# A change to a kernel

A Trainium2 kernel in raw Bass for eight cores. Each change is traced through the code before it is run; then its result is given, and at the end why.

## The inputs

From the reference program:

~~~python
D_MODEL = 2048
BATCH = 1
SEQ = 512
DEPTH = 1
D_MIX = D_MODEL
D_ATTN = D_MIX // 2
D_CONV = D_MIX - D_ATTN
ATTN_HEAD_DIM = 64
ATTN_VALUE_DIM = 2 * ATTN_HEAD_DIM
N_ATTN_HEADS = D_ATTN // ATTN_VALUE_DIM
QK_COLS = N_ATTN_HEADS * 2 * ATTN_HEAD_DIM
V_COLS = N_ATTN_HEADS * ATTN_VALUE_DIM
GLU_COLS = 2 * D_CONV
D_IN_PROJ = 2 * QK_COLS + V_COLS + GLU_COLS
CONV_WIDTH = 31
QUERY_BLOCK = 128
REL_BUCKETS = 32
REL_MAX_EXACT = REL_BUCKETS // 2
REL_MAX_DISTANCE = 128
PEER_HEADS = 8
PEER_N_KEYS = 128
PEER_N_EXPERTS = PEER_N_KEYS * PEER_N_KEYS
PEER_KEY_DIM = 256
PEER_HALF_DIM = PEER_KEY_DIM // 2
PEER_TOPK = 16
PEER_TOKEN_BLOCK = 128
LN_EPS = 1e-5
DEEPNORM_ALPHA = (2.0 * DEPTH) ** 0.25
DEEPNORM_BETA = (8.0 * DEPTH) ** -0.25
kernel_name = "hybrid_diffattn_conformer_peer_deepnorm"
_drawn_inputs = setup_inputs
def setup_inputs(seed: int = 0) -> dict:
    key = jax.random.key(seed)
    ks = jax.random.split(key, 24)
    f32 = jnp.float32
    nrm = lambda k, shape: jax.random.normal(k, shape, f32)
    L = DEPTH
    return {
        "x": nrm(ks[0], (BATCH, SEQ, D_MODEL)),
        "w_in": nrm(ks[1], (L, D_MODEL, D_IN_PROJ)) * D_MODEL ** -0.5,
        "b_glu": 0.02 * nrm(ks[2], (L, GLU_COLS)),
        "conv_w": nrm(ks[3], (L, CONV_WIDTH, D_CONV)) * CONV_WIDTH ** -0.5,
        "conv_b": 0.02 * nrm(ks[4], (L, D_CONV)),
        "conv_ln_g": 1.0 + 0.02 * nrm(ks[5], (L, D_CONV)),
        "conv_ln_b": 0.02 * nrm(ks[6], (L, D_CONV)),
        "lambda_q1": 0.1 * nrm(ks[7], (L, ATTN_HEAD_DIM)),
        "lambda_k1": 0.1 * nrm(ks[8], (L, ATTN_HEAD_DIM)),
        "lambda_q2": 0.1 * nrm(ks[9], (L, ATTN_HEAD_DIM)),
        "lambda_k2": 0.1 * nrm(ks[10], (L, ATTN_HEAD_DIM)),
        "subln_g": 1.0 + 0.02 * nrm(ks[11], (L, ATTN_VALUE_DIM)),
        "rel_bias": 0.1 * nrm(ks[12], (REL_BUCKETS, N_ATTN_HEADS)),
        "w_out": nrm(ks[13], (L, D_MIX, D_MODEL)) * (D_MIX ** -0.5) * DEEPNORM_BETA,
        "ln1_g": 1.0 + 0.02 * nrm(ks[14], (L, D_MODEL)),
        "ln1_b": 0.02 * nrm(ks[15], (L, D_MODEL)),
        "peer_wq": nrm(ks[16], (L, D_MODEL, PEER_HEADS * PEER_KEY_DIM)) * D_MODEL ** -0.5,
        "peer_keys": nrm(ks[17], (L, PEER_HEADS, 2, PEER_N_KEYS, PEER_HALF_DIM)) * PEER_HALF_DIM ** -0.5,
        "peer_u": nrm(ks[18], (L, PEER_N_EXPERTS, D_MODEL)) * D_MODEL ** -0.5,
        "peer_v": nrm(ks[19], (L, PEER_N_EXPERTS, D_MODEL)) * DEEPNORM_BETA,
        "ln2_g": 1.0 + 0.02 * nrm(ks[20], (L, D_MODEL)),
        "ln2_b": 0.02 * nrm(ks[21], (L, D_MODEL)),
    }
def setup_inputs(seed=0):
    import zlib
    import numpy as np
    out = dict(_drawn_inputs(seed))
    spreads = {}
    factors = {'b_glu': 2.91,
     'conv_ln_g': 2.832,
     'conv_ln_b': 3.117,
     'lambda_q2': 3.453,
     'lambda_k2': 5.172,
     'ln2_g': 8.247,
     'ln2_b': 7.945,
     'lambda_q1': 3.561,
     'lambda_k1': 4.627,
     'subln_g': 2.932}
    for name, (base, spread) in spreads.items():
        noise = np.random.default_rng([zlib.crc32(name.encode()), seed]).standard_normal(out[name].shape)
        drawn = base * np.exp(spread * noise) if base else spread * noise
        out[name] = __import__('jax').numpy.asarray(drawn.astype(out[name].dtype))
    for name, factor in factors.items():
        out[name] = (out[name] * factor).astype(out[name].dtype)
    return out
~~~

## The kernel

This version passes the check below. Parts that the changes do not touch are left out, as marked.

~~~python
import math
from contextlib import ExitStack
import numpy as np
import concourse.bass as bass
from concourse import mybir
from concourse.alu_op_type import AluOpType as ALU
F32 = mybir.dt.float32
F32R = mybir.dt.float32r
U32 = mybir.dt.uint32
ACT = mybir.ActivationFunctionType
AX_X = mybir.AxisListType.X
CORES = 8
P = 128
T = 512
OWN = T // CORES
D = 2048
KT = D // P
CB = 512
HEADS = 8
DH = 64
DC = 1024
CT = DC // P
TAPS = 31
HALO = TAPS - 1
CONV_T = HALO + OWN
CH_PAR = TAPS + 5
# ... lines 27 to 32 left out
EPS = 1e-5
# ... lines 34 to 37 left out
QK_COLS = HEADS * 2 * DH
V_COL0 = 2 * QK_COLS
GLU_COL0 = V_COL0 + HEADS * 2 * DH
# ... lines 41 to 43 left out
LK, UK = 4, 2
RAW_SLOTS = 6
HI_SLOTS = 6
KEY_SLOTS = 4
SLOT_BYTES = LK * 512 * 4
# ... lines 49 to 60 stand in the diff
    return LOADS[u // 2], 2 * LOADS[:u // 2].count(LOADS[u // 2]) + u % 2
U_WQ = at("W", 0)
WIDE = [u for u in range(UNITS) if unit(u)[0] in "GKX"]
# ... lines 64 to 68 left out
GLU_T_BANKS = (6, 7)
Q_BANKS = (4, 5)
QT_BANKS = (6, 4)
# ... lines 72 to 78 stand in the diff
LN_BANK = 7
QP_BANKS = (0, 1)
SC_BANKS = (6, 7)
# ... lines 82 to 85 left out
LAST_REST = ("G", 20)
TAIL_AT = ("G", 0)
# ... lines 88 to 108 left out
def follow(kind, n):
    v = at(kind, n)
    w = wide_before(v) + HI_SLOTS
    return WIDE[w] if w < len(WIDE) else max(v, WIDE[-1])
FREE_AT = ([-1, -3, -1] + [-2] * (RAW_SLOTS - 3) + [at("K", 12 + n // 2) for n in range(KEY_SLOTS)]
           + [at("O", 0)] + [at("O", 3)] * 3 + [at("O", 7)] + [at("K", 14)] * LATE_KEY_SLOTS + [at("X", 7)] * 2)
# ... lines 115 to 120 left out
    before = [max((k for k in range(l) if slots[k] == slots[l]), default=None) for l in range(len(slots))]
# ... lines 122 to 133 left out
    def wait(self, behind=0):
        if self.total > behind:
            self.eng.wait_ge(self.sem, self.total - behind)
def layer(nc, first_rows, x_tailT, x_restT, x_loads, x_own, par, lam_rows, weights, rel_bias_t,
# ... lines 138 to 141 left out
    def place(name, shape, dt, at=None):
        size = (int(np.prod(shape[1:])) * 4 + 31) // 32 * 32
        if at is None:
            at = top[0]
# ... lines 146 to 163 left out
    mixT = place("mixT", [P, KT, OWN], F32, X_TAIL)[0]
# ... lines 165 to 174 left out
    pad_s = pars[:, CT * CH_PAR + HALO + 1:CT * CH_PAR + HALO + 1 + T]
    ident = fixed("ident", [P, P], F32)
    alpha_id = fixed("alpha_id", [OWN, P], F32)
# ... lines 178 to 188 left out
    ms = fixed("ms", [P, HEADS // 2], F32)
# ... lines 190 to 228 left out
    sq_junk, e_ = place("sq_junk", [P, HEADS // 2, P], F32, HI + UK * CB * 4)[0::2]
# ... lines 230 to 263 left out
    with ctx:
        psum = ctx.enter_context(nc.psum_tensor("psum", [P, 8, CB], F32))
# ... lines 266 to 276 left out
        unit_used = sem("unit_used")
# ... lines 278 to 283 left out
        kT_ok, kT_late = sem("kT_ok"), sem("kT_late")
# ... lines 285 to 290 left out
        mix_conv, mix_attn = sem("mix_conv"), sem("mix_attn")
# ... lines 292 to 295 left out
        ms_ok, ms_std, ms_rec, attn_ok, attn_t = (sem(n) for n in (
# ... lines 297 to 299 left out
        ln_in, ln_stat, ln_halves, ln_step = sem("ln_in"), sem("ln_stat"), sem("ln_halves"), sem("ln_step")
# ... lines 301 to 331 left out
        def _(sp):
# ... lines 333 to 336 left out
            def load(l):
                s = slot_of[l]
                if load_before[l] is not None:
                    sp.wait_ge(unit_used, 2 * load_before[l] + 2)
                elif homes[s] == MISC:
                    sp.wait_ge(cl_mul, 1)
                elif homes[s] == EX:
                    sp.wait_ge(p_ps, HEADS)
                elif s in STAGE_SLOTS:
                    sp.wait_ge(stage_lo, 2 + UK * STAGE_SLOTS.index(s))
                    sp.wait_ge(stage_own, STAGE_SLOTS.index(s) + 1)
                elif s >= RAW_SLOTS:
                    sp.wait_ge(unit_used, FREE_AT[s] + 1)
# ... lines 350 to 368 left out
        def _(pool):
# ... lines 370 to 378 left out
            for half in range(2):
                nc.gpsimd.affine_select(out=pair_sum[:, :], in_=pair_sum[:, :], compare_op=ALU.not_equal, fill=1.0,
                                        base=-half * OWN, pattern=[[-1, OWN]], channel_multiplier=1).then_inc(consts, 1)
                pool.wait_ge(consts, 6 + half)
            def mask_bias(h):
                pool.wait_ge(bias_in[h % 2], 16 * (h // 2 + 1))
                b = bias_t[0:OWN, h % 2, :]
                nc.gpsimd.tensor_tensor(bias_t[OWN:P, h % 2, :], b, pad_s[0:OWN, :], ALU.add).then_inc(bias_ok, 1)
                pool.wait_ge(bias_ok, 2 * h + 1)
                nc.gpsimd.tensor_tensor(b, b, pad_s[0:OWN, :], ALU.add).then_inc(bias_ok, 1)
            def pick_rows():
                pool.wait_ge(unit_used, at("X", 5) + 1)
                pool.wait_ge(consts, 7)
                nc.gpsimd.tensor_copy(row_pick[:, :, :], ident[0:GB_ROWS, 0:GB_ROWS].unsqueeze(2).broadcast_to([GB_ROWS, GB_ROWS, OWN])).then_inc(pick_ok, 1)
            def last_columns():
# ... lines 394 to 396 left out
                nc.gpsimd.tensor_tensor(y[:, cols], y[:, cols], gb2[:, 0, cols], ALU.mult).then_inc(y_zg, 1)
                pool.wait_ge(y_zg, 1)
                nc.gpsimd.tensor_tensor(y[:, cols], y[:, cols], gb2[:, 1, cols], ALU.add).then_inc(y_pool, 1)
            def gather(table, slots, arrived, j):
                s = j % len(slots)
                if j < len(slots):
                    pool.wait_ge(unit_used, 2 * max(l for l in range(UNITS // 2) if slot_of[l] == slots[s]) + 2)
# ... lines 404 to 442 left out
        def _(act):
            def stage_high(kts):
                for kt in kts:
                    nc.scalar.activation(actT[:, kt, 0, :], stage_x(kt), ACT.Copy).then_inc(stage_hi, 1)
            def high(u):
# ... lines 448 to 462 left out
                if n >= HI_SLOTS:
                    act.wait_ge(unit_used, WIDE[n - HI_SLOTS] + 1)
# ... lines 465 to 473 left out
            def keep_keys(n, heads):
                act.wait_ge(unit_used, at("K", n) + 1)
                for h in heads:
                    nc.scalar.activation(kT[:, h, :], psum[:, K_BANKS[h % 4], :], ACT.Copy).then_inc(kT_ok, 1)
            def keep_glu(i, part):
                act.wait_ge(unit_used, at("G", (2 * i + part + 1) * BLOCK_UNITS - 1) + 1)
                if i:
                    act.wait_ge(glu_t, part + 1)
                nc.scalar.activation(glu_raw[:, part, :], psum[0:CONV_T, GLU_BANKS[2 * i + part], :], ACT.Copy).then_inc(glu_out, 1)
            def gate_sigmoid(i):
# ... lines 484 to 487 left out
                for c in range(4):
                    nc.scalar.activation(glu_sg[:, c, :], psum[:, GLU_T_BANKS[i], c * CONV_T:(c + 1) * CONV_T], ACT.Sigmoid,
                                         bias=chan[:, 4 * i + c, TAPS + 4:TAPS + 5]).then_inc(gate_sig, 1)
            def keep_queries(b):
                act.wait_ge(unit_used, at("Q", b * BLOCK_UNITS + BLOCK_UNITS - 1) + 1)
                if b:
                    act.wait_ge(q_t, 1)
                nc.scalar.activation(qs[:, :], psum[:, Q_BANKS[b], :], ACT.Copy, scale=DH ** -0.5).then_inc(qs_ok, 1)
            def conv_mean():
                act.wait_ge(cl_sum, 1)
                nc.scalar.activation(conv_mu[:, :], psum[:, CONV_BANK, 0:OWN], ACT.Copy, scale=1.0 / DC).then_inc(cl_mu, 1)
            def conv_squares():
                act.wait_ge(cl_sub, 1)
                nc.scalar.activation(conv_sq[:, :, :], conv_y[:, :, :], ACT.Square).then_inc(cl_sq, 1)
            def conv_deviation():
                act.wait_ge(cl_sum, 2)
                nc.scalar.activation(conv_std[:, :], psum[:, CONV_BANK, 0:OWN], ACT.Sqrt, scale=1.0 / DC, bias=EPS).then_inc(cl_std, 1)
            def conv_swish():
                act.wait_ge(cl_mul, 1)
                for ct in range(CT):
                    nc.scalar.activation(mixT[:, CT + ct, :], conv_y[:, ct, :], ACT.Silu, scale=chan[:, ct, TAPS + 1:TAPS + 2],
                                         bias=chan[:, ct, TAPS + 2:TAPS + 3]).then_inc(mix_conv, 1)
# ... lines 510 to 514 left out
            def first_biases():
# ... lines 516 to 518 left out
            def exps(h):
                act.wait_ge(at_max, h + 1)
                nc.scalar.activation(ex[:, h % 2, :], ex[:, h % 2, :], ACT.Exp, bias=neg_max[:, h:h + 1],
                                     accum_out=esum[:, h:h + 1]).then_inc(at_exp, 1)
                if h + 2 < HEADS:
# ... lines 524 to 528 left out
            def keep_px(n):
                b, c = divmod(n, 4)
                if c < 3:
                    act.wait_ge(px_ps, 3 * b + c + 1)
                else:
                    act.wait_ge(unit_used, at("X", 2 * b + 1) + 1)
# ... lines 535 to 552 stand in the diff
                act.dma_start(x1[:, HALF:D], x_own).then_inc(own_in, 16)
            def load_norm_rows():
                act.wait_ge(unit_used, at("X", 5) + 1)
                act.dma_start(gb_rows_s[:, :], gb_rows).then_inc(gb_in, 16)
            def keep_last_norm():
                act.wait_ge(gb2_ps, 4)
                for part in range(2):
                    for b in range(2):
                        nc.scalar.activation(gb2[:, part, b * CB:(b + 1) * CB], psum[:, GB2_BANKS[part][b], :], ACT.Copy).then_inc(gb2_ok, 1)
            def load_sub_keys():
                act.wait_ge(unit_used, at("V", KT - 1) + 1)
                act.dma_start(keysT[:, :, :], keys_t).then_inc(keys_in, 16)
            def first_deviation():
                act.wait_ge(ln_square, 1)
                nc.scalar.activation(ln_rstd[:, :], ln_var[:, :], ACT.Sqrt, bias=EPS).then_inc(ln_std, 1)
            def last_norm():
                act.wait_ge(y_var, 1)
                nc.scalar.activation(y_own[2][:, :], y_own[1][:, :], ACT.Sqrt, bias=EPS).then_inc(y_std, 1)
                act.wait_ge(y_shift, 1)
                act.wait_ge(gelu_ok, SLOTS)
                cols = slice(LAST_CUTS[2], HALF)
                nc.scalar.activation(y[:, cols], psum[:, ACC[1], LAST_CUTS[2] - CB:HALF - CB], ACT.Identity,
                                     scale=y_own[2][:, :], bias=y_own[3][:, :]).then_inc(y_z, 1)
# ... lines 576 to 587 left out
            def keep_queries2(g):
                act.wait_ge(unit_used, U_WQ + (g + 1) * BLOCK_UNITS)
# ... lines 590 to 601 left out
            def then(kind, n, task, *args):
                after[at(kind, n)].append(lambda: task(*args))
            def when_used(kind, n, task, *args):
                after[follow(kind, n)].append(lambda: task(*args))
            then("G", 1, load_parameters)
# ... lines 607 to 614 stand in the diff
            then("K", 7, keep_glu, 1, 1)
            then("K", 7, keep_queries, 0)
            then("K", 7, keep_keys, 7, range(0, 4))
# ... lines 618 to 639 left out
            for n in range(KT):
                then("X", min(n // 4 * 2 + 3, 7), keep_px, n)
                if n == 7:
# ... lines 643 to 651 stand in the diff
            for g in range(3):
                then("W", (9, 21, 29)[g], keep_queries2, g)
            then("W", 10, x1_copy)
            then("W", 12, gate_exp, 0)
# ... lines 656 to 670 left out
            nc.scalar.activation(ms[:, 1:2], ms[:, 0:1], ACT.Sqrt)
# ... lines 672 to 674 left out
        def _(pe):
            def parts(u):
                return hi[:, wide_before(u) % HI_SLOTS, :, :], unit_low(u)
            def key_unit(u, r):
                w = parts(u)
                for kk in range(UK):
                    kt = r * UK + kk
                    if kt < STAGED:
                        pe.wait_ge(stage_lo, kt + 1)
# ... lines 684 to 688 left out
                    for c in range(4):
                        for n, (wi, ai) in enumerate(PRODUCTS):
                            last = nc.tensor.matmul(psum[:, K_BANKS[c], :], w[wi][:, kk, c * P:(c + 1) * P], actT[:, kt, ai, :],
                                                    start=(kt == 0 and n == 0), stop=(kt == KT - 1 and n == 2))
                last.then_inc(unit_used, 1)
            def key_pair_unit(u, pair, r):
                w = [p.rearrange("p j (h c) -> p (j h) c", h=2) for p in parts(u)]
                for kk in range(2 * UK):
                    kt = r * 2 * UK + kk
                    for c in range(2):
                        if kt == 0:
                            pe.wait_ge(kT_ok, 2 * pair + c + 1)
                        for n, (wi, ai) in enumerate(PRODUCTS):
                            last = nc.tensor.matmul(psum[:, K_BANKS[2 * pair + c], :], w[wi][:, kk, c * P:(c + 1) * P], actT[:, kt, ai, :],
                                                    start=(kt == 0 and n == 0), stop=(kt == KT - 1 and n == 2))
                last.then_inc(unit_used, 1)
            def glu_unit(u, b, r):
                w = parts(u)
                for kk in range(UK):
                    kt = r * UK + kk
                    if kt == STAGED:
                        pe.wait_ge(tail_lo, 1)
                    if b >= 2 and kt == 0:
                        pe.wait_ge(glu_out, b - 1)
                    for n, (wi, ai) in enumerate(PRODUCTS):
                        last = nc.tensor.matmul(psum[0:CONV_T, GLU_BANKS[b], :], actT[:, kt, ai, T - CONV_T:T], w[wi][:, kk, :],
                                                start=(kt == 0 and n == 0), stop=(kt == KT - 1 and n == 2))
                last.then_inc(unit_used, 1)
            def own_unit(u, kt0, bank, lhs, first, end):
# ... lines 718 to 722 left out
                last.then_inc(unit_used, 1)
            def query_unit(u, b, r):
# ... lines 725 to 729 left out
                own_unit(u, r * UK, Q_BANKS[b], lambda kt: x_tail[:, kt, TAIL - OWN:TAIL], r == 0, r == BLOCK_UNITS - 1)
            def map_unit(u, b, r):
                if r % 2 == 0:
                    return
                if b == 0:
                    pe.wait_ge(p_lo, HEADS)
                for c in range(4):
# ... lines 737 to 740 left out
                    for kk in range(LK):
                        v = u - 1 + kk // UK
                        wide = (hi[:, wide_before(v) % HI_SLOTS, kk % UK, c * P:(c + 1) * P], unit_low(v)[:, kk % UK, c * P:(c + 1) * P])
                        for m, (wi, ai) in enumerate(PRODUCTS):
                            last = nc.tensor.matmul(psum[:, bank, :], wide[wi], (pT_hi, pT_lo)[ai][:, kk, :],
                                                    start=(kk == 0 and m == 0), stop=(kk == LK - 1 and m == 2))
                            if c == 3 and m == 2 and kk % UK == UK - 1:
                                last.then_inc(unit_used, 1)
                    if c < 3:
                        last.then_inc(px_ps, 1)
# ... lines 751 to 760 stand in the diff
                    kt = r * UK + kk
                    if b == 0:
# ... lines 763 to 771 stand in the diff
                l = u * UK // LK
# ... lines 773 to 780 stand in the diff
                                            start=(part == 0 and r == 0), stop=(part == 1 and r == CT - 1))
                last.then_inc(unit_used, 1)
            def wq_unit(u, i, r):
                if i == 0:
                    pe.wait_ge(x1T_ok, r // 4 + 1)
                own_unit(u, query_tile(r), ACC[i], lambda kt: x1T[:, kt, :], r == 0, r == BLOCK_UNITS - 1)
            def glu_transposes(i, part):
                pe.wait_ge(glu_out, 2 * i + part + 1)
                if part:
                    pe.wait_ge(gate_sig, 4 * i + 4)
                for c in range(4):
                    last = nc.tensor.transpose(psum[:, GLU_T_BANKS[i], c * CONV_T:(c + 1) * CONV_T],
                                               glu_raw[:, part, c * P:(c + 1) * P], ident[0:CONV_T, 0:CONV_T])
# ... lines 794 to 804 left out
            def logits(h):
# ... lines 806 to 811 left out
                else:
                    pe.wait_ge(kT_late, h - 5)
                nc.tensor.matmul(psum[:, LOGIT_BANK, :], qblk[:, h, :], kT[:, h, :], start=True, stop=True).then_inc(logit_ok, 1)
            def turn_maps(h):
# ... lines 816 to 818 left out
                else:
                    pe.wait_ge(conv_in_ok, 2)
                for k in range(T // P):
# ... lines 822 to 830 stand in the diff
                for _ in range(n):
                    nc.tensor.matmul(psum[:, bank, 0:P], ones[:, :], ones[:, :], start=True, stop=True)
            def norm_rows(row, bank):
# ... lines 834 to 836 left out
            def first_norm_rows(part):
                pe.wait_ge(gb_in, 16)
                pe.wait_ge(pick_ok, 1)
                for b in range(2):
                    norm_rows(4 * part + 2 * b, GB1_BANKS[part][b]).then_inc(gb1_ok, 1)
            def last_norm_rows():
                for part in range(2):
                    for b in range(2):
                        norm_rows(8 + 4 * part + 2 * b, GB2_BANKS[part][b]).then_inc(gb2_ps, 1)
# ... lines 846 to 857 left out
            def scores(g):
# ... lines 859 to 866 left out
                for r in range(4):
                    half, sub = divmod(r, 2)
                    head = half * PH // 2 + g
                    last = nc.tensor.matmul(psum[half * OWN:(half + 1) * OWN, SC_BANKS[g % 2], (g // 2 * 2 + sub) * NK:(g // 2 * 2 + sub + 1) * NK],
                                            qpT[:, g % 2, r, :], keysT[:, 2 * head + sub, :], start=True, stop=True)
                last.then_inc(sc_ps, 1)
# ... lines 873 to 879 stand in the diff
            then("K", 7, turn_queries, 0)
            then("K", 8, logits, 0)
# ... lines 882 to 894 left out
            then("K", 15, turn_maps, 5)
            then("K", 15, logits, 6)
# ... lines 897 to 908 stand in the diff
            then("W", 28, scores, 2)
            pe.wait_ge(consts, 2)
            keep_clock(20, GLU_BANKS[0])
            pe.wait_ge(consts, 7)
            for u in range(UNITS):
# ... lines 914 to 917 left out
                kind, n = unit(u)
                if kind == "G":
                    glu_unit(u, n // BLOCK_UNITS, n % BLOCK_UNITS)
                elif kind == "K" and n < BLOCK_UNITS:
                    key_unit(u, n)
                elif kind == "K":
                    key_pair_unit(u, (n - BLOCK_UNITS) // 4, n % 4)
                elif kind == "Q":
                    query_unit(u, n // BLOCK_UNITS, n % BLOCK_UNITS)
                elif kind == "X":
                    map_unit(u, n // 2, n)
                elif kind == "V":
                    value_unit(u, *value_part(n))
# ... lines 931 to 937 stand in the diff
            def add_rows(j):
                pe.wait_ge(spread_ok, j + 1)
# ... lines 940 to 958 left out
            for b in range(2):
                for h in range(2):
                    nc.tensor.matmul(psum[h * OWN:(h + 1) * OWN, ACC[b], :], alpha_id[:, 0:OWN],
                                     x1[0:OWN, (2 * h + b) * CB:(2 * h + b + 1) * CB], start=True, stop=False)
            for j in range(SLOTS):
                add_rows(j)
                if j == SLOTS - 3:
                    keep_clock(10, QP_BANKS[0])
            join_halves()
        @block.vector
        def _(dve):
            def stage_low(kts):
                for kt in kts:
                    dve.wait_ge(stage_hi, kt + 1)
                    nc.vector.tensor_tensor(actT[:, kt, 1, :], stage_x(kt), actT[:, kt, 0, :].bitcast(F32), ALU.subtract).then_inc(stage_lo, 1)
# ... lines 974 to 1012 left out
            def lambda_sums():
                nc.vector.tensor_tensor(lam_pr[:, :, :], lam_in[:, 0:4:2, :], lam_in[:, 1:4:2, :], ALU.mult).then_inc(lam_step, 1)
                dve.wait_ge(lam_step, 1)
                nc.vector.reduce_sum(lam_s[:, :], lam_pr[:, :, :], AX_X).then_inc(lam_step, 1)
                nc.vector.tensor_scalar(sub_g, sub_g, 1.0 - LAMBDA_INIT, None, ALU.mult).then_inc(lam_step, 1)
            def map_signs():
                dve.wait_ge(lam_exp, 1)
                nc.vector.tensor_tensor(neg_lam[:, :], lam_s[:, 1:2], lam_s[:, 0:1], ALU.subtract).then_inc(lam_step, 1)
                nc.vector.memset(alpha_id[:, :], 0.0).then_inc(lam_step, 1)
                dve.wait_ge(lam_step, 5)
                dve.wait_ge(consts, 7)
                nc.vector.tensor_scalar(alpha_id[:, 0:OWN], ident[0:OWN, 0:OWN], ALPHA, None, ALU.mult).then_inc(alpha_ok, 1)
                nc.vector.memset(sign[0:OWN, :], 1.0).then_inc(lam_step, 1)
                nc.vector.tensor_scalar(sign[OWN:P, :], neg_lam[OWN:P, :], -LAMBDA_INIT, None, ALU.add).then_inc(lam_step, 1)
            def glu_value(i):
                half = slice(4 * i, 4 * i + 4)
                dve.wait_ge(glu_t, 2 * i + 2)
                dve.wait_ge(gate_sig, 4 * i + 4)
                for c in range(4):
                    nc.vector.scalar_tensor_tensor(conv_in[:, 4 * i + c, :], psum[:, GLU_T_BANKS[i], c * CONV_T:(c + 1) * CONV_T],
                                                   chan[:, 4 * i + c, TAPS + 3:TAPS + 4], glu_sg[:, c, :], ALU.add, ALU.mult).then_inc(glu_step, 1)
                dve.wait_ge(glu_step, 4 * i + 4)
                nc.vector.tensor_tensor(conv_in[:, half, 0:HALO], conv_in[:, half, 0:HALO],
                                        valid.unsqueeze(1).broadcast_to([P, 4, HALO]), ALU.mult).then_inc(conv_in_ok, 1)
            conv = Steps(dve, conv_step)
            def conv_taps(i, t0, t1):
                half = slice(4 * i, 4 * i + 4)
# ... lines 1040 to 1057 left out
            def query_blocks(b):
# ... lines 1059 to 1061 left out
                for m in range(2):
                    rows = slice(m * DH, (m + 1) * DH)
                    last = nc.vector.reduce_sum(qblk[rows, 4 * b:4 * b + 4, m * OWN:(m + 1) * OWN], both[rows, :, :, :], AX_X)
                last.then_inc(qblk_ok, 1)
            def over_channels(t):
                return t[:, :].unsqueeze(1).broadcast_to([P, CT, OWN])
# ... lines 1068 to 1078 left out
            def conv_scale():
                dve.wait_ge(cl_std, 1)
                nc.vector.reciprocal(conv_std[:, :], conv_std[:, :]).then_inc(cl_rstd, 1)
                dve.wait_ge(cl_rstd, 1)
                nc.vector.tensor_tensor(conv_y[:, :, :], conv_y[:, :, :], over_channels(conv_std), ALU.mult).then_inc(cl_mul, 1)
# ... lines 1084 to 1092 left out
            def map_weights(h):
                dve.wait_ge(at_exp, h + 1)
                nc.vector.reciprocal(rsum[:, h:h + 1], esum[:, h:h + 1]).then_inc(at_rec, 1)
# ... lines 1096 to 1098 left out
                nc.vector.tensor_scalar(jmat[:, h % 2, :], pair_sum[:, :], rsum[:, h:h + 1], sign[:, :], ALU.mult, ALU.mult).then_inc(map_w, 1)
            def map_low(h):
                dve.wait_ge(p_hi, h + 1)
                heads = slice(h * OWN, (h + 1) * OWN)
                nc.vector.tensor_tensor(pT_lo[:, :, heads], psum[:, TURN_BANK, 0:4 * OWN].rearrange("p (k t) -> p k t", k=4),
                                        pT_hi[:, :, heads].bitcast(F32), ALU.subtract).then_inc(p_lo, 1)
            def keep_late_keys():
# ... lines 1106 to 1125 stand in the diff
                dve.wait_ge(ln_in, b + 1)
                nc.vector.bn_stats(ln_stats[:, b, :], cols).then_inc(ln_stat, 1)
            def first_norm():
# ... lines 1129 to 1136 left out
                nc.vector.scalar_tensor_tensor(ln_var[:, :], ln_dev[:, :], ln_dev[:, :], var, ALU.mult, ALU.add).then_inc(ln_square, 1)
                step(nc.vector.tensor_copy(ln_mean[:, :], mean))
                dve.wait_ge(ln_std, 1)
                step(nc.vector.reciprocal(ln_rstd[:, :], ln_rstd[:, :]))
                for b in range(2):
                    cols = slice(b * CB, (b + 1) * CB)
                    dve.wait_ge(gb1_ok, 3 + b)
                    step.wait(b)
                    step(nc.vector.scalar_tensor_tensor(x1[:, cols], x1[:, cols], ln_mean[:, :], psum[:, GB1_BANKS[0][b], :], ALU.subtract, ALU.mult))
                    step.wait()
                    nc.vector.scalar_tensor_tensor(x1[:, cols], x1[:, cols], ln_rstd[:, :], psum[:, GB1_BANKS[1][b], :], ALU.mult, ALU.add).then_inc(ln_y, 1)
# ... lines 1148 to 1175 left out
            def route_head(g):
# ... lines 1177 to 1194 left out
                for half in range(2):
                    rank = bass.AP(pick_f, half * TOPK, [[2 * TOPK, P], [1, TOPK], [0, TOPK]])
                    places = bass.AP(iota_top, 0, [[TOPK, P], [0, TOPK], [1, TOPK]])
                    route(nc.vector.tensor_tensor(one[half], rank, places, ALU.is_equal))
                for half in range(2):
                    names = bass.AP(top_f, half * TOPK, [[2 * TOPK, P], [0, TOPK], [1, TOPK]])
                    route.wait(1)
                    route(nc.vector.tensor_tensor(one[half], one[half], names, ALU.mult))
                for half in range(2):
                    route.wait(1)
                    route(nc.vector.reduce_sum(ij[:, half, :], one[half], AX_X))
                route.wait()
                route(nc.vector.scalar_tensor_tensor(name_f[:, :], ij[:, 0, :], float(NK), ij[:, 1, :], ALU.mult, ALU.add))
                route.wait()
                s = slice(g * TOPK, (g + 1) * TOPK)
# ... lines 1210 to 1213 left out
            def gates(g):
# ... lines 1215 to 1218 left out
                route(nc.vector.reciprocal(gsum[:, 1:2], gsum[:, 0:1]))
                route.wait()
                nc.vector.tensor_scalar(e, e, gsum[:, 1:2], None, ALU.mult).then_inc(gate_ok, 1)
            def dot(j):
# ... lines 1223 to 1225 left out
                nc.vector.scalar_tensor_tensor(row, row, 1.0, x1[:, :], ALU.mult, ALU.mult, accum_out=dots[:, j:j + 1]).then_inc(dot_ok, 1)
            def spread_weight(j):
# ... lines 1228 to 1231 left out
                nc.vector.tensor_scalar(spread[:, j % SPREADS, :], pair_sum[:, :], gelu[:, j:j + 1], gate[:, j:j + 1],
                                        ALU.mult, ALU.mult).then_inc(spread_ok, 1)
            after = {u: [] for u in range(UNITS)}
            def then(kind, n, task, *args):
                after[at(kind, n)].append(lambda: task(*args))
            def when_used(kind, n, task, *args):
                after[follow(kind, n)].append(lambda: task(*args))
            then("G", 6, bias_by_distance)
            then("G", 7, lambda_sums)
            then("G", 13, map_signs)
            then("G", 23, glu_value, 0)
            then("G", 25, conv_taps, 0, 0, 4)
# ... lines 1244 to 1256 stand in the diff
            then("K", 13, query_blocks, 1)
            then("K", 13, map_weights, 1)
            then("K", 13, map_low, 0)
            then("K", 13, softmax_start, 2)
            then("K", 13, conv_taps, 1, 18, 23)
# ... lines 1262 to 1264 left out
            then("K", 15, conv_taps, 1, 23, 27)
# ... lines 1266 to 1268 left out
            then("K", 15, conv_taps, 1, 27, 31)
# ... lines 1270 to 1281 left out
            then("X", 1, softmax_start, 7)
            then("X", 1, map_weights, 6)
            then("X", 1, map_weights, 7)
# ... lines 1285 to 1293 stand in the diff
            for u in range(FIRST_LATE):
                window_parts(u, tail_low, rest_low)
                if u in WIDE:
# ... lines 1297 to 1333 left out
            nc.vector.scalar_tensor_tensor(y_own[1][:, :], y_own[0][:, :], y_own[0][:, :], var, ALU.mult, ALU.add).then_inc(y_var, 1)
            last(nc.vector.tensor_copy(y_mv[:, 0:1], mean))
            dve.wait_ge(y_std, 1)
            last(nc.vector.reciprocal(y_own[2][:, :], y_own[2][:, :]))
            last.wait()
            nc.vector.scalar_tensor_tensor(y_own[3][:, :], y_mv[:, 0:1], -1.0, y_own[2][:, :], ALU.mult, ALU.mult).then_inc(y_shift, 1)
            dve.wait_ge(gb2_ok, 4)
            for n in range(2):
                cols = slice(LAST_CUTS[n], LAST_CUTS[n + 1])
                if n == 1:
                    dve.wait_ge(y_z, 1)
                last(nc.vector.scalar_tensor_tensor(y[:, cols], psum[:, ACC[n], 0:LAST_CUTS[n + 1] - LAST_CUTS[n]], y_mv[:, 0:1], gb2[:, 0, cols],
                                                    ALU.subtract, ALU.mult))
                last.wait()
                nc.vector.scalar_tensor_tensor(y[:, cols], y[:, cols], y_own[2][:, :], gb2[:, 1, cols], ALU.mult, ALU.add).then_inc(y_cols, 1)
def in_slot_order(rows):
    return rows.reshape(-1, P, rows.shape[1]).transpose(1, 0, 2).reshape(P, LK * CB)
def weight_loads(w_in, w_out, wq):
    loads = []
    for l, kind in enumerate(LOADS):
        n = 2 * LOADS[:l].count(kind)
        b, r = divmod(n, BLOCK_UNITS)
        w, col = w_in, 0
        if kind == "X":
            continue
        if kind == "G":
            b, col = (2, 0, 3, 1)[b], GLU_COL0
        elif kind == "K" and n < BLOCK_UNITS:
            col = QK_COLS
        elif kind == "K":
            row, col = n % 4 * LK * P, QK_COLS + CB + (n - BLOCK_UNITS) // 4 * CB // 2
            loads.append(in_slot_order(w[row:row + 2 * LK * P, col:col + CB // 2]))
            continue
# ... lines 1367 to 1373 stand in the diff
        row, col = r * UK * P, col + b * CB
        if kind == "W":
# ... lines 1376 to 1378 left out
def kernel(x, w_in, b_glu, conv_w, conv_b, conv_ln_g, conv_ln_b, lambda_q1, lambda_k1, lambda_q2, lambda_k2, subln_g,
# ... lines 1380 to 1383 left out
    channels = np.concatenate([np.asarray(conv_w)[0], np.asarray(conv_b), np.asarray(conv_ln_g), np.asarray(conv_ln_b),
                               np.asarray(b_glu)[0].reshape(2, DC)]).reshape(CH_PAR, CT, P).transpose(2, 1, 0).reshape(P, CT * CH_PAR)
    by_pairs = np.asarray(peer_wq).reshape(D, 2, PH // 2, CB // 2).transpose(0, 2, 1, 3).reshape(D, D)
    shared = {
        "weights": weight_loads(np.asarray(w_in)[0], np.asarray(w_out)[0], by_pairs), "peer_u": peer_u, "peer_v": peer_v,
        "lam_rows": np.broadcast_to(np.concatenate([np.asarray(a) for a in (lambda_q1, lambda_k1, lambda_q2, lambda_k2)]), (P, 4, DH)),
# ... lines 1390 to 1396 left out
    for c in range(CORES):
# ... lines 1398 to 1400 left out
        turned = window.T.reshape(KT, P, T).transpose(1, 0, 2)
# ... lines 1402 to 1406 left out
        par = np.concatenate([channels, np.broadcast_to(halo_row, (P, HALO)), np.asarray(subln_g)[0][:, None],
                              np.broadcast_to(pad_row, (P, T))], axis=1)
        first = [np.concatenate([turned[:, kt, :] for kt in range(2)] + [k_first[:, 0:UK * CB]], axis=1),
                 np.concatenate([k_first[:, UK * CB:]] + [turned[:, kt, :] for kt in range(2, STAGED)], axis=1)]
# ... lines 1411 to 1414 left out
    args = {n: nc.dram_tensor(n, a.shape, F32, kind="ExternalInput").ap() for n, a in in_maps[0].items()}
    out = nc.dram_tensor("out", (OWN, D), F32, kind="ExternalOutput").ap()
# ... lines 1417 to 1419 left out
~~~

## The check

Each version is built for the chip and then run in the instruction-level simulator with its race detector on. The run must end, and the outputs must be finite and agree with the reference within bounds. A version can fail by a data race, a semaphore race, a deadlock, NaN or inf, wrong values, a read of memory that it has not written, or a refusal by the build. The simulator fills memory that was never written with NaN and refuses most reads of bytes that still belong to an earlier tile.

## Change 1, to the kernel above

~~~diff
--- before.py
+++ after.py
@@ -49,12 +49,16 @@
 LATE_KEY_SLOTS = 2
 ROOMS = RAW_SLOTS + KEY_SLOTS + 7 + LATE_KEY_SLOTS
 BLOCK_UNITS = KT // UK
-LOADS = ("KGGGGG" * 2 + "KGG" + "GQ" * 4 + "K" + "QQKQQKKK" + "O" * 5 + "XOXVVXVVXVVVVOO" + "A" * 8 + "W" * 16)
+LOADS = ("KGGG" + "KGGGGGGG" + "KGG" + "GQ" * 4 + "K" + "QQKQQKKK" + "O" * 5 + "XOXVVXVVOXOVVVV" + "A" * 8 + "W" * 16)
 UNITS = len(LOADS) * LK // UK
 def query_tile(r):
     return (0, 8, 4, 12)[r // 2] + r % 2 * UK
 def value_part(n):
-    return n // 2 % 2, n // 4 * 2 + n % 2
+    if n < KT // 2:
+        return n // 2 % 2, n // 4 * 2 + n % 2
+    return (n - KT // 2) // 4, KT // 4 + n % 4
+def attention_part(n):
+    return n // 4 % 2, n // 8 * 4 + n % 4
 def at(kind, n):
     return 2 * [l for l, k in enumerate(LOADS) if k == kind][n // 2] + n % 2
 def unit(u):
@@ -72,7 +76,7 @@
 CONV_BANK, LOGIT_BANK, TURN_BANK = 4, 6, 7
 PX_BANKS = (0, 1)
 PX_KEPT = 8
-PV_BANK = 7
+PV_BANKS = (7, 3)
 AT_BANK = 6
 ACC = (5, 4, 3, 2)
 X1_BANKS = (6, 7, 0, 1)
@@ -535,18 +539,21 @@
                 if n >= PX_KEPT:
                     act.wait_ge(unit_used, at("V", 4 * (b - 2) + 3) + 1)
                 nc.scalar.activation(pxT[:, n % PX_KEPT, :], psum[:, PX_BANKS[n % len(PX_BANKS)], :], ACT.Copy).then_inc(px_ok, 1)
-            def head_squares():
+            def root_table():
                 nc.scalar.activation(ms[:, 0:1], rsum[:, 0:1], ACT.Sqrt).then_inc(ms_ok, 1)
+            def head_squares(half):
                 act.wait_ge(ms_ok, 1)
-                act.wait_ge(unit_used, at("V", KT - 1) + 1)
-                for i in range(HEADS // 2):
-                    nc.scalar.activation(sq_junk[:, i, :], psum[:, PV_BANK, i * P:(i + 1) * P], ACT.Square,
-                                         accum_out=ms[:, i:i + 1]).then_inc(ms_ok, 1)
-                act.wait_ge(ms_ok, HEADS // 2 + 1)
-                nc.scalar.activation(ms[:, :], ms[:, :], ACT.Sqrt, scale=1.0 / P, bias=EPS).then_inc(ms_std, 1)
-            def keep_attn():
-                act.wait_ge(attn_t, 1)
-                nc.scalar.activation(mixT[:, 0:HEADS, :], psum[:, AT_BANK, :].rearrange("p (k t) -> p k t", k=HEADS),
+                act.wait_ge(unit_used, at("V", (11, 15)[half]) + 1)
+                for i in range(2):
+                    n = 2 * half + i
+                    nc.scalar.activation(sq_junk[:, n, :], psum[:, PV_BANKS[half], i * P:(i + 1) * P], ACT.Square,
+                                         accum_out=ms[:, n:n + 1]).then_inc(ms_ok, 1)
+                act.wait_ge(ms_ok, 2 * half + 3)
+                pair = ms[:, 2 * half:2 * half + 2]
+                nc.scalar.activation(pair, pair, ACT.Sqrt, scale=1.0 / P, bias=EPS).then_inc(ms_std, 1)
+            def keep_attn(half):
+                act.wait_ge(attn_t, half + 1)
+                nc.scalar.activation(mixT[:, 4 * half:4 * half + 4, :], psum[:, AT_BANK, 2 * half * P:2 * (half + 1) * P].rearrange("p (k t) -> p k t", k=4),
                                      ACT.Copy, scale=sub_g).then_inc(mix_attn, 1)
             def load_residual():
                 act.wait_ge(unit_used, at("X", 3) + 1)
@@ -607,8 +614,8 @@
             then("G", 10, store_bias)
             then("G", 11, lambda_exp)
             when_used("G", 7, keep_glu, 0, 0)
-            when_used("K", 2, gate_sigmoid, 0)
-            when_used("K", 3, first_biases)
+            when_used("G", 10, gate_sigmoid, 0)
+            when_used("G", 11, first_biases)
             when_used("G", 15, keep_glu, 0, 1)
             then("G", 27, keep_glu, 1, 0)
             then("K", 6, gate_sigmoid, 1)
@@ -643,9 +650,12 @@
                     then("X", 7, load_residual)
                 if n == 11:
                     then("X", 7, load_norm_rows)
-            then("V", 15, head_squares)
+            then("V", 11, root_table)
+            then("V", 11, head_squares, 0)
+            then("V", 15, keep_attn, 0)
+            then("V", 15, head_squares, 1)
             then("V", 15, load_sub_keys)
-            then("O", 15, keep_attn)
+            then("V", 15, keep_attn, 1)
             then("W", 5, first_deviation)
             for b in range(2):
                 then("W", 5, keep_x1T, b)
@@ -751,10 +761,11 @@
             def value_unit(u, b, r):
                 w = unit_raw(u)
                 l = u * UK // LK
-                if b == 0 and r == 0:
+                if r == 0:
                     pe.wait_ge(alpha_ok, 1)
+                    pe.wait_ge(kT_late, 2)
                     for half in range(2):
-                        nc.tensor.matmul(psum[half * OWN:(half + 1) * OWN, PV_BANK, :], alpha_id[:, OWN:P], pad_s[0:OWN, :],
+                        nc.tensor.matmul(psum[half * OWN:(half + 1) * OWN, PV_BANKS[b], 0:2 * P], alpha_id[:, OWN:P], pad_s[0:OWN, 0:2 * P],
                                          start=True, stop=False)
                 pe.wait_ge(raw_in[slot_of[l]], 16 * slot_of[:l + 1].count(slot_of[l]))
                 for kk in range(UK):
@@ -763,9 +774,9 @@
                         pe.wait_ge(px_ok, kt + 1)
                     for c in range(4):
                         h = 4 * b + c
-                        last = nc.tensor.matmul(psum[c % 2 * OWN:(c % 2 + 1) * OWN, PV_BANK, h // 2 * P:(h // 2 + 1) * P],
+                        last = nc.tensor.matmul(psum[c % 2 * OWN:(c % 2 + 1) * OWN, PV_BANKS[b], c // 2 * P:(c // 2 + 1) * P],
                                                 pxT[:, kt % PX_KEPT, h * OWN:(h + 1) * OWN], w[:, kk, c * P:(c + 1) * P],
-                                                start=False, stop=(kt == KT - 1 and h >= HEADS - 2))
+                                                start=False, stop=(kt == KT - 1 and c >= 2))
                 last.then_inc(unit_used, 1)
             def rows_unit(u, part, b, r):
                 w = unit_raw(u)
@@ -773,8 +784,8 @@
                 if part == 0 and r == 0:
                     pe.wait_ge(mix_conv, CT)
                     pe.wait_ge(qs_ok, 2)
-                if part == 1 and r == 0:
-                    pe.wait_ge(mix_attn, 1)
+                if part == 1 and b == 0 and r % 4 == 0:
+                    pe.wait_ge(mix_attn, r // 4 + 1)
                 pe.wait_ge(raw_in[slot_of[l]], 16 * slot_of[:l + 1].count(slot_of[l]))
                 for h in range(2):
                     last = nc.tensor.matmul(psum[h * OWN:(h + 1) * OWN, ACC[b], :], mixT[:, (CT if part == 0 else 0) + r, :], w[:, h, :],
@@ -822,9 +833,9 @@
                     last = nc.tensor.matmul(psum[:, TURN_BANK, k * OWN:(k + 1) * OWN], ex[:, h % 2, k * P:(k + 1) * P], jmat[:, h % 2, :],
                                             start=True, stop=True)
                 last.then_inc(p_ps, 1)
-            def attn_transposes():
-                for i in range(HEADS // 2):
-                    pe.wait_ge(attn_ok, i // 2 + 1)
+            def attn_transposes(half):
+                pe.wait_ge(attn_ok, half + 1)
+                for i in (2 * half, 2 * half + 1):
                     last = nc.tensor.transpose(psum[:, AT_BANK, i * P:(i + 1) * P], attn[:, i * P:(i + 1) * P], ident[:, :])
                 last.then_inc(attn_t, 1)
             def keep_clock(n, bank):
@@ -873,7 +884,7 @@
             after = {u: [] for u in range(UNITS)}
             def then(kind, n, task, *args):
                 after[at(kind, n)].append(lambda: task(*args))
-            then("K", 2, glu_transposes, 0, 0)
+            then("G", 10, glu_transposes, 0, 0)
             then("G", 19, glu_transposes, 0, 1)
             then("G", 27, glu_transposes, 1, 0)
             then("K", 6, glu_transposes, 1, 1)
@@ -897,12 +908,14 @@
             then("O", 2, logits, 7)
             then("O", 5, turn_maps, 6)
             then("O", 7, turn_maps, 7)
-            then("O", 15, attn_transposes)
+            then("V", 14, attn_transposes, 0)
+            then("A", 7, attn_transposes, 1)
             then("A", 15, first_norm_rows, 0)
             then("A", 15, join_first)
             then("A", 15, first_norm_rows, 1)
+            then("A", 15, keep_clock, 7, AT_BANK)
             then("A", 15, x1_transposes, 0)
-            then("A", 15, keep_clock, 2, PV_BANK)
+            then("A", 15, keep_clock, 2, PV_BANKS[0])
             then("W", 1, x1_transposes, 1)
             then("W", 7, scores, 0)
             then("W", 20, scores, 1)
@@ -931,7 +944,7 @@
                 elif kind == "W":
                     wq_unit(u, n // BLOCK_UNITS, n % BLOCK_UNITS)
                 else:
-                    rows_unit(u, "OA".index(kind), n // CT, n % CT)
+                    rows_unit(u, "OA".index(kind), *(attention_part(n) if kind == "A" else divmod(n, CT)))
                 for task in after[u]:
                     task()
             scores(3)
@@ -1106,20 +1119,20 @@
                 dve.wait_ge(unit_used, at("K", 15) + 1)
                 for h in (6, 7):
                     nc.vector.tensor_copy(kT[:, h, :], psum[:, K_BANKS[h % 4], :]).then_inc(kT_late, 1)
-            def head_norm():
-                dve.wait_ge(ms_std, 1)
-                nc.vector.reciprocal(ms[:, :], ms[:, :]).then_inc(ms_rec, 1)
-                dve.wait_ge(ms_rec, 1)
+            def head_norm(half):
+                pair = slice(2 * half, 2 * half + 2)
+                dve.wait_ge(ms_std, half + 1)
+                nc.vector.reciprocal(ms[:, pair], ms[:, pair]).then_inc(ms_rec, 1)
+                dve.wait_ge(ms_rec, half + 1)
                 a3 = attn[:, :].rearrange("p (h c) -> p h c", c=P)
-                for i in (0, 2):
-                    nc.vector.tensor_tensor(a3[:, i:i + 2, :], psum[:, PV_BANK, i * P:(i + 2) * P].rearrange("p (h c) -> p h c", c=P),
-                                            ms[:, i:i + 2].unsqueeze(2).broadcast_to([P, 2, P]), ALU.mult).then_inc(attn_ok, 1)
+                nc.vector.tensor_tensor(a3[:, pair, :], psum[:, PV_BANKS[half], 0:2 * P].rearrange("p (h c) -> p h c", c=P),
+                                        ms[:, pair].unsqueeze(2).broadcast_to([P, 2, P]), ALU.mult).then_inc(attn_ok, 1)
             def halves_factor():
                 dve.wait_ge(p_ps, HEADS)
                 nc.vector.tensor_scalar(half_sum, pair_sum[:, :], 0.5, None, ALU.mult).then_inc(half_ok, 1)
             def add_mix(b):
                 cols = x1[:, b * CB:(b + 1) * CB]
-                dve.wait_ge(unit_used, at("A", CT * b + CT - 1) + 1)
+                dve.wait_ge(unit_used, at("A", 4 * b + 11) + 1)
                 dve.wait_ge(own_in, 16)
                 nc.vector.scalar_tensor_tensor(cols, x1[:, HALF + b * CB:HALF + (b + 1) * CB], ALPHA, psum[:, ACC[b], :],
                                                ALU.mult, ALU.add).then_inc(ln_in, 1)
@@ -1244,13 +1257,13 @@
             then("G", 27, conv_taps, 0, 4, 8)
             then("G", 29, conv_taps, 0, 8, 12)
             then("G", 31, conv_taps, 0, 12, 14)
-            then("K", 7, conv_taps, 0, 14, 29)
+            then("K", 7, conv_taps, 0, 14, 26)
             then("K", 7, glu_value, 1)
             then("K", 7, query_blocks, 0)
-            then("K", 9, conv_taps, 0, 29, 31)
-            then("K", 9, conv_taps, 1, 0, 5)
+            then("K", 9, conv_taps, 0, 26, 31)
+            then("K", 9, conv_taps, 1, 0, 2)
             then("K", 11, softmax_start, 0)
-            then("K", 11, conv_taps, 1, 5, 11)
+            then("K", 11, conv_taps, 1, 2, 11)
             then("K", 11, map_weights, 0)
             then("K", 11, softmax_start, 1)
             then("K", 11, conv_taps, 1, 11, 18)
@@ -1285,9 +1298,10 @@
             then("X", 1, map_low, 6)
             then("X", 1, map_low, 7)
             then("X", 1, halves_factor)
-            then("V", 15, head_norm)
+            then("V", 11, head_norm, 0)
+            then("V", 15, head_norm, 1)
             for b in range(2):
-                then("A", CT * b + CT - 1, add_mix, b)
+                then("A", 4 * b + 11, add_mix, b)
             then("W", 2, first_norm)
             then("W", 7, join_queries2, 0)
             then("W", 11, route_head, 0)
@@ -1367,7 +1381,7 @@
         elif kind == "V":
             (b, r), col = value_part(n), V_COL0
         elif kind in "OA":
-            b, r = divmod(n, CT)
+            b, r = attention_part(n) if kind == "A" else divmod(n, CT)
             tiles = [w_out[(kt + (CT if kind == "O" else 0)) * P:][:P, h * HALF + b * CB:][:, :CB] for kt in (r, r + 1) for h in range(2)]
             loads.append(in_slot_order(np.concatenate(tiles)))
             continue
~~~

### Trace

1. The diff, in order.
   - LOADS: the first twelve go from `KGGGGG` twice to `KGGG`+`KGGGGGGG`, and the tail becomes `XOXVVXVVOXOVVVV`.
   - `value_part` is changed and `attention_part` is new. Both also steer the host packing.
   - `PV_BANK` 7 becomes `PV_BANKS = (7, 3)`.
   - ACT: `root_table`, `head_squares(half)` and `keep_attn(half)` touch ms, ms_ok, ms_std, mix_attn and bank 6.
   - ACT: `gate_sigmoid` and `first_biases` are re-keyed to G 10 and G 11.
   - PE: `value_unit` seeds two banks, `rows_unit` waits on mix_attn twice, and `attn_transposes(half)` is split.
   - PE: `glu_transposes(0,0)` moves to G 10, and a `keep_clock(7, AT_BANK)` is added.
   - DVE: `head_norm(half)` is split, `add_mix` waits at A 11 and 15, and the conv tap ranges are recut.

2. Load counts. Old first twelve: 2 K, 10 G. New: 1+1 K, 3+7 G, the same. The tail has 4 X, 3 O and 8 V both ways. From load 12 on the head part is identical, so G 20 onward, K 4 onward and O 0 to O 9 keep their unit numbers, and the FREE_AT entries on K and O stand. X 7 moves one load later. The allocator that consumes it is left out.

3. Does the earlier K 2 starve? K 2 and 3 move from units 12, 13 to 8, 9 and use kt 4 to 7. The waits for the rest window in `key_unit` and the placement of `window_parts` are left out, so the printed lines neither show nor exclude a stall. Nothing can be concluded from them.

4. GLU handshake under the new order. G 7 is now unit 11. `follow` adds six wide units, so `keep_glu(0,0)` runs on ACT after `high(17)`, which waits for unit 11 to be used. PE stops after G 10 (unit 14) in `glu_transposes(0,0)` for glu_out 1. Unit 11 precedes unit 14, so no cycle forms. The old distances were 9, 15 and 12: the same gap of three. `gate_sigmoid(0)` moves to unit 20, whose `high` waits for unit 14, also already used. PE needs gate_sig 4 only after G 19, unit 23. Leaving the transposes at K 2 would have hung, since unit 8 precedes G 7.

5. Parameter tasks. `bias_by_distance` and `lambda_sums` shift on DVE from units 8, 9 to 10, 11. Their ACT partners at G 10 and G 11 stay at units 14, 15, still later. `map_signs` at G 13 is unmoved.

6. `value_part` by hand. n=0..3 gives (0,0),(0,1),(1,0),(1,1); n=8..11 gives b=0, r=4..7; n=12..15 gives b=1, r=4..7. All sixteen pairs occur once, and each even n has r and r+1 in one load, as the host packs. With eight pxT slots, is a slot overwritten too early? `keep_px` for n=8..11 waits for V 3, which ends kt 0..3 for both b; n=12..15 waits for V 7, which ends kt 4..7. Afterwards slots hold kt 8..15, which both last blocks read. `px_ok` is waited by b=0 before b=1 in PE order.

7. Seeding. At r==0 each b writes `PV_BANKS[b], 0:2 * P` in two halves with `start=True` from the zero columns of alpha_id. The Trainium skill's PSUM page says such a matmul clears bits over the whole bank on the quadrants written; the halves are quadrants 0-1 and 2-3, so neither disturbs the other. Later writes use `c // 2 * P`, at most column 255, inside the seeded range. `stop` falls on c=2 and c=3 at kt 15, one per half.

8. Is bank 3 still in use at V 2? `kT_late` reaches 2 with the copies of heads 6 and 7, and the new `pe.wait_ge(kT_late, 2)` covers it. Whether K_BANKS holds 3 is left out, but heads 4 and 5 are already released through the earlier logits. Bank 7 was last read by `map_low(7)`; the X units wait `p_lo, HEADS` first. The next printed user of bank 3, `ACC[2]` in W, follows PE's wait for mix_attn 2, which implies `head_norm(1)` finished.

9. Collisions in the overlap. `head_squares(0)` waits for V 11, the final b=0 unit, and reads bank 7 while V 12..15 write bank 3. DVE reads bank 7 only after ms_std 1. Those are separate banks, which the PSUM page says run cleanly together.

10. Counters. ms_ok: root 1, then 3, then 5; the waits are `2 * half + 3` = 3 and 5. ms_std 1, 2; ms_rec 1, 2; attn_ok 1, 2; attn_t 1, 2; mix_attn 1, 2. Each matches its wait. The ms column pairs are disjoint, so DVE's reciprocal of columns 0-1 does not meet ACT's accumulations into 2-3. `root_table` writes column 0 and is waited for by `ms_ok, 1`.

11. Cycle hunt across V 11 to A 8. ACT squares(0) needs V 11; DVE norm(0) needs ms_std 1; PE after V 14 needs attn_ok 1; ACT keep_attn(0) needs attn_t 1; then squares(1) needs V 15, which PE issues after the transposes. A 0 needs mix_attn 1. After A 7, PE needs attn_ok 2, supplied through squares(1), which precedes keep_attn(1) on ACT. The chain moves forward only.

12. Bank 6. `attn_transposes(1)` writes it after A 7; A 0 already waited mix_attn 1, so keep_attn(0)'s read is over. The added `keep_clock` writes it after A 8 waited mix_attn 2. join_first's and GB1_BANKS' lines are left out; the visible LN_BANK is 7. x1_transposes comes later on the same queue.

13. Earlier writes into shared SBUF. sq_junk sits at `HI + UK * CB * 4`, in hi slots. The last wide unit is X 7, before V 8, and the squares wait for V 11, so the hi readers are done. attn's place is left out. mixT overlays x_tail, whose query readers finished long before.

14. A blocks. `attention_part`: n=0..3 b0 r0..3, 4..7 b1 r0..3, 8..11 b0 r4..7, 12..15 b1 r4..7. r<4 reads mixT 0..3, the first half. All O units, which carry `start`, precede A. r=7 falls on n=11 and n=15, exactly `4 * b + 11`. DVE reads bank 5 while PE writes bank 4.

15. Layout. Head h sits at bank b, column c//2, partition half c%2. Squares and norm use pair 2*half+i, and the transposes restore columns i*P, so keep_attn's four slices are heads 4*half..4*half+3. Taps 0..26..31 and 0..2..11 cover without gap.

16. Weighing: no printed line shows a fault. The riskiest new access is the V 2 seed of bank 3, closed by `pe.wait_ge(kT_late, 2)`. What remains open is only unseen placement (rest window, slots, attn). The forecast is a pass.

Verdict before the run: it passes the check (chance of passing: 82 in 100).

### Result

The version passed the check.

## Why change 1 passed

A near version failed with a data race:

~~~text
PsumBankConflict: PSUM bank conflict (core 0): DVE READ(psum) and the earlier PE WRITE(psum) both use PSUM bank 7, partitions 0-31, and nothing orders them: the earlier instruction is PE instruction #1102 and engine DVE is only synchronized with PE instructions through #1092.
Prior Instruction I-2778 :  PE Matmult out=[dt.float32@psum_set+3584:[[4096, 128], [1, 128]]] in=[dt.float32@ones_72_set:[[128, 128], [1, 128]], dt.float32@ones_72_set:[[128, 128], [1, 128]]] start_tensor_calc=True stop_tensor_calc=True tile_size=(128, 128) tile_position=(0, 0) 
[cut]
~~~

From that version to this one:

~~~diff
--- before.py
+++ after.py
@@ -914,5 +914,5 @@
             then("A", 15, join_first)
             then("A", 15, first_norm_rows, 1)
-            then("A", 15, keep_clock, 7, PV_BANKS[0])
+            then("A", 15, keep_clock, 7, AT_BANK)
             then("A", 15, x1_transposes, 0)
             then("A", 15, keep_clock, 2, PV_BANKS[0])
~~~

The riskiest addition is the idle-clock work after `first_norm_rows` part 1: `then("A", 15, keep_clock, 7, AT_BANK)`. `keep_clock` issues matmuls into `psum[:, bank, 0:P]` with no `then_inc` and no wait, so its bank must have no other reader in flight. Bank 6 qualifies as far as the printed lines go: its earlier reader is `keep_attn`, and PE has passed `pe.wait_ge(mix_attn, r // 4 + 1)` with value 2 at A 8, before A 15. That `GB1_BANKS` and `join_first` keep off bank 6 is not printed and rests on the pass.

The near version differs only in the bank, `PV_BANKS[0]`, which is 7. Its message shows such a write (the clock of 2 on bank 7 after `x1_transposes` stands in both versions, so the clock of 7 is the one meant): the output at `psum_set+3584` is 7 × 512, both inputs are `ones_72_set`, and a DVE read of bank 7 follows PE #1102 while DVE is synchronized only through #1092. The DVE read is not named. Likely it is the first norm reading the `join_first` result, since `LN_BANK = 7`; the use of `LN_BANK` is left out.

The rule, from the Trainium skill's PSUM page: two engines may not touch one bank and quadrant at once, and PSUM is to be guarded by semaphore; the message reports this pair because nothing orders them. The kernel before the change had no clock matmuls between `first_norm_rows` and `x1_transposes` 0.

On a chip. No chip run of this version is shown, and a pass in the simulator leaves that open.

The trace in hindsight. The forecast was right. Step 12 is closest to what decided it: "The added `keep_clock` writes it after A 8 waited mix_attn 2" holds, and bank 6 against `LN_BANK` 7 is what separates the two versions. Step 16 is false in "What remains open is only unseen placement": step 12 had also left the banks of `join_first` and `GB1_BANKS` open, and the near version fails over the bank given to that clock. Step 16 also misplaces the risk in "The riskiest new access is the V 2 seed of bank 3": that seed is the same in both versions, and the clock's bank decides between them. The pass settles, for the simulator, step 3's doubt about a stall, step 12's banks and step 13's place of attn. Steps 2, 3, 8, 12 and 13 rested partly on left-out lines (step 2 on the allocator, step 8 on `K_BANKS`).

To carry over. When filler matmuls without waits are added to the PE queue, check which engine may still read their target PSUM bank at that point, including results that PE has just produced for another engine.
